# A change to a kernel

A Trainium2 kernel in raw Bass. Each change is traced through the code before it is run; then its result is given, and at the end why.

## The inputs

From the reference program:

~~~python
D_MODEL = 1024
BATCH = 1
SEQ = 512
DEPTH = 1
HEAD_DIM = 64
FOX_HEADS = 8
SB_HEADS = 4
POOL_GROUPS = 4
POOL_WINDOWS = (2, 4, 8, 16)
POOL_GROUP_DIM = 64
FOX_W = FOX_HEADS * HEAD_DIM
SB_W = SB_HEADS * HEAD_DIM
POOL_W = POOL_GROUPS * POOL_GROUP_DIM
D_MIX = FOX_W + POOL_W + SB_W
Q_BLOCK = 128
EPS = 1e-6
NEG = -1e30
IN_SPLITS = (
    FOX_W, FOX_W, FOX_W, FOX_W,
    FOX_HEADS,
    POOL_W, POOL_W,
    SB_W, SB_W, SB_W, SB_W,
)
D_IN = sum(IN_SPLITS)
DEPTH_2 = 2
N_A_LAYERS = DEPTH_2 // 2
N_B_LAYERS = DEPTH_2 - N_A_LAYERS
M_HEADS = 4
M_DV = D_MODEL // M_HEADS
M_DK = M_DV // 2
M_CHUNK = 64
GATE_CAP = 15.0
M_QK_W = M_HEADS * M_DK
M_V_W = M_HEADS * M_DV
M_IN_COLS = 2 * M_QK_W + 2 * M_V_W + 2 * M_HEADS
M_SPLITS = [M_QK_W, 2 * M_QK_W, 2 * M_QK_W + M_V_W, 2 * M_QK_W + 2 * M_V_W, 2 * M_QK_W + 2 * M_V_W + M_HEADS]
A_HEAD_DIM = 64
A_Q_HEADS = D_MODEL // A_HEAD_DIM
A_KV_HEADS = 4
A_GROUP = A_Q_HEADS // A_KV_HEADS
WINDOW = 128
PLE_DIM = 256
def setup_inputs(seed=0):
    out = dict(first_inputs(seed))
    for name, value in second_inputs(seed + 1).items():
        if name != "x":
            out[name + "_2"] = value
    return out
def setup_inputs(seed=0):
    import zlib
    import numpy as np
    out = dict(_drawn_inputs(seed))
    spreads = {}
    factors = {'norm_g': 4.388,
     'q_norm_g': 31.036,
     'k_norm_g': 26.308,
     'pool_scale': 22.882,
     'a_b_igate_2': 200.0,
     'a_head_norm_g_2': 200.0,
     'kv_b_2': 8.0,
     'b_b_q_2': 47.857,
     'b_sinks_2': 8.0,
     'b_b_o_2': 4.247,
     'ple_b_gate_2': 8.0,
     'a_b_fgate_2': 8.0}
    for name, (base, spread) in spreads.items():
        noise = np.random.default_rng([zlib.crc32(name.encode()), seed]).standard_normal(out[name].shape)
        drawn = base * np.exp(spread * noise) if base else spread * noise
        out[name] = __import__('jax').numpy.asarray(drawn.astype(out[name].dtype))
    for name, factor in factors.items():
        out[name] = (out[name] * factor).astype(out[name].dtype)
    return out
~~~

## The kernel

This version passes the check below. Parts that the changes do not touch are left out, as marked.

~~~python
from contextlib import ExitStack
import numpy as np
import concourse.bass as bass
from concourse import mybir
F32 = mybir.dt.float32
F32R = mybir.dt.float32r
I32 = mybir.dt.int32
BF16 = mybir.dt.bfloat16
ACT = mybir.ActivationFunctionType
ALU = mybir.AluOpType
P = 128
T = 512
NT = T // P
D = 1024
KD = D // P
D_FF = 4 * D
HALF_FF = D_FF // 2 // P
HD = 64
FOX_HEADS, SB_HEADS, POOL_GROUPS = 8, 4, 4
M_HEADS, M_DK, M_DV = 4, 128, 256
Q_HEADS = 16
POOL_WINDOWS = (2, 4, 8, 16)
PAD = POOL_WINDOWS[-1]
ROPE_DIM, ROPE_THETA = 16, 500000.0
ROPE_APART = 32
ALPHA = float((2 * 2) ** 0.25)
EPS, LN_EPS, CAP = 1e-6, 1e-5, 15.0
QK_SCALE = HD ** -0.5
NEG = -1e30
RAW_SLOTS, W_SLOTS = 2, 4
X_PARTS = 4
# ... lines 32 to 47 stand in the diff
PHASES += [(n.format(1), t, b, e) for n, t, b, e in _MLP]
class Phase:
    def __init__(self, first, tiles, per_tile, act_before, dve_before, reader):
        self.first, self.tiles, self.per_tile, self.reader = first, tiles, per_tile, reader
        self.blocks = int(tiles * per_tile)
        self.last = first + self.blocks
        self.act_before, self.dve_before = act_before, dve_before
        self.before = act_before if reader == "act" else dve_before
        self.bank_read = {}
def plan():
    out, block, act, dve, held = {}, 0, 0, 0, {}
    for name, tiles, per_tile, reader in PHASES:
        ph = out[name] = Phase(block, tiles, per_tile, act, dve, reader)
        ph.bank_read = dict(held)
        banks = VALUE_BANKS.get(name, [i % ACC for i in range(tiles)])
# ... lines 63 to 68 left out
PLAN, N_BLOCKS = plan()
def constant_columns():
# ... lines 71 to 81 left out
    count = np.minimum(np.arange(PAD)[None, None, :] + 1.0, window[:, :, None])
# ... lines 83 to 95 left out
    at, cols = {}, []
    for name, a in parts.items():
        a = np.asarray(a, np.float32)
        at[name] = (sum(x.shape[1] for x in cols), a.shape[1])
        cols.append(a)
    return at, np.ascontiguousarray(np.concatenate(cols, 1))
CONST_AT, CONSTANTS = constant_columns()
# ... lines 103 to 112 left out
def grouped(eng, n, step, group=4):
    full = n // group
# ... lines 115 to 128 left out
def build(nc, x, weights, constants, params, positions, ple_in, out):
    with ExitStack() as ctx:
        def sb(name, shape, dt=F32, where=None):
            if where is None:
                return ctx.enter_context(nc.sbuf_tensor(name, shape, dt, side="right"))
            return where.enter_context(nc.sbuf_tensor(name, shape, dt, side="left"))
        def sem(name):
            return ctx.enter_context(nc.semaphore(name))
        X = sb("X", [P, KD, T])
        A_hi = sb("A_hi", [P, KD, T], F32R, ctx)
        A_lo = sb("A_lo", [P, KD, T], F32R, ctx)
        W_raw = sb("W_raw", [P, RAW_SLOTS, KD * P])
        W_hi = sb("W_hi", [P, W_SLOTS, KD * P], F32R, ctx)
        W_lo = sb("W_lo", [P, W_SLOTS, KD * P], F32R, ctx)
        CONST = sb("CONST", [P, CONSTANTS.shape[1]])
        PARAM = sb("PARAM", [P, N_PARAMS])
# ... lines 145 to 149 left out
        SMALL = sb("SMALL", [P, 64])
# ... lines 151 to 158 left out
        with ExitStack() as part:
# ... lines 160 to 170 left out
            with ExitStack() as sub:
# ... lines 172 to 175 left out
                PR, PT = sb("PR", [P, 2, T], F32, sub), sb("PT", [P, 4, T], F32, sub)
# ... lines 177 to 186 left out
        with ExitStack() as part:
            MQK = sb("MQK", [P, 8, T], F32, part)
            V2 = sb("V2", [P, NT, M_HEADS, M_DV + 1], F32, part)
            with ExitStack() as sub:
                X1_hi, X1_lo = sb("X1_hi", [P, T], F32R, sub), sb("X1_lo", [P, T], F32R, sub)
            O2 = sb("O2", [P, 8, T], F32, part)
            MCOL = sb("MCOL", [P, NT, 2, M_HEADS], F32, part)
            DEC = sb("DEC", [P, M_HEADS, PACKED], F32, part)
            STATS = sb("STATS", [P, M_HEADS, NT, 6], F32, part)
# ... lines 196 to 201 stand in the diff
                SELECT_B = sb("SELECT_B", [68, M_HEADS * P], BF16, sub)
        with ExitStack() as part:
            QK3 = sb("QK3", [P, 10, T], F32, part)
            V3 = sb("V3", [P, NT, 2, P], F32, part)
            RAWQ = sb("RAWQ", [P, 2, T], F32, part)
# ... lines 207 to 220 left out
        PS = ctx.enter_context(nc.psum_tensor("PS", [P, 8, T], F32))
        def const(name, width=None, row=slice(None), skip=0):
            at, full = CONST_AT[name]
            return CONST[row, at + skip:at + skip + (width or full)]
        def param(name, i=0, rows=slice(None)):
            at = PARAM_AT[name][0]
            return PARAM[rows, at + i:at + i + 1]
# ... lines 228 to 232 left out
        w_hi, w_lo = sem("w_hi"), sem("w_lo")
        raw_hi, raw_lo = sem("raw_hi"), sem("raw_lo")
        block_done = sem("block_done")
        sums_read = {"act": sem("sums_read_act"), "dve": sem("sums_read_dve")}
        by_act, by_dve = sums_read["act"], sums_read["dve"]
        a_hi, a_lo = sem("a_hi"), sem("a_lo")
# ... lines 239 to 241 left out
        stats_done, mean_ready = sem("stats_done"), sem("mean_ready")
        var_ready, sd_ready = sem("var_ready"), sem("sd_ready")
        rstd_cols, rstd_ready = sem("rstd_cols"), sem("rstd_ready")
        mean_cols, mean_held, tokens_summed = sem("mean_cols"), sem("mean_held"), sem("tokens_summed")
# ... lines 246 to 252 stand in the diff
        ones_set = sem("ones_set")
        rows_zeroed = sem("rows_zeroed")
        mix_ready = sem("mix_ready")
        gated = sem("gated")
# ... lines 257 to 259 left out
        qk_sq, qk_lo, qk_ms, qk_sd, qk_normed = (sem("qk_" + n) for n in ("sq", "lo", "ms", "sd", "normed"))
        sb_att_later = sem("sb_att_later")
        head_mean_in, minus_in = sem("head_mean_in"), sem("minus_in")
        fox_soft, fox_rows, fox_gates_in = sem("fox_soft"), sem("fox_rows"), sem("fox_gates_in")
# ... lines 264 to 269 stand in the diff
            sem("m_" + n) for n in ("spread", "dec", "scored", "w", "weighed", "var", "sd", "normed", "turned"))
        m_scaled = sem("m_scaled")
        late_gates = sem("late_gates")
        x1_hi, x1_lo = sem("x1_hi"), sem("x1_lo")
        half_gated, half_embedded = sem("half_gated"), sem("half_embedded")
        HALVES, HALF_BANKS = (slice(0, 2 * P), slice(2 * P, T)), (3, 5)
# ... lines 276 to 322 left out
        def packed_scores(h, j=None, skip=0):
            banks = PS[:, 3:6, :] if h % 2 == 0 else PS[:, 0:3, :]
# ... lines 325 to 328 left out
        def packed(buffer, slot, j=None, skip=0, width=None):
# ... lines 330 to 365 left out
        A_STAGE = {n: i for i, n in enumerate(["norm", "mixed1", "x1", "mixed2", "ln0", "ln1", "ple0", "mixed3",
# ... lines 367 to 415 left out
        def _(pe):
            def product(phase, hi, lo, ready, ready_at, beside=None, woven=False,
                        between=None, by_halves=False, apart=False, order=range(KD)):
                ph = PLAN[phase]
                per = max(1, int(ph.per_tile))
                def bank_free(i):
                    if i in ph.bank_read:
                        reader, count = ph.bank_read[i]
                        pe.wait_ge(sums_read[reader], count)
                def low_products(k):
# ... lines 426 to 430 left out
                    for i in range(WOVEN):
                        slot = (ph.first + i) % W_SLOTS
                        done = pe.matmul(PS[:, i, :], W_hi[:, slot, k * P:k * P + P], moving, start=False,
# ... lines 434 to 436 left out
                def weave():
# ... lines 438 to 457 left out
                    if apart:
                        pe.wait_ge(a_lo, ready_at + KD)
                def tile_by_halves(j):
                    slot = (ph.first + j) % W_SLOTS
                    pe.wait_ge(sums_read[ph.reader], ph.before + j - ACC + 1)
                    pe.wait_ge(w_lo, ph.first + j + 1)
                    for half, bank in zip(HALVES, HALF_BANKS):
                        for k in range(KD):
# ... lines 466 to 468 left out
                            done = pe.matmul(PS[:, bank, half], W_hi[:, slot, w], lo[:, k, half], start=False,
                                             stop=k == KD - 1)
                        done.then_inc(half_gated if half is HALVES[0] else block_done, 1)
                def tile(i, j):
# ... lines 473 to 484 left out
                    else:
                        pe.wait_ge(sums_read[ph.reader], ph.before + i - ACC + 1)
                    for b in range(per):
                        slot = (ph.first + j * per + b) % W_SLOTS
                        pe.wait_ge(w_lo, i * per + (ph.first + b + 1))
                        for count, k in enumerate(order):
# ... lines 491 to 495 left out
                            first, last = at == 0, at == per * KD - 1
                            pe.matmul(PS[:, bank, :], W_hi[:, slot, w], hi[:, kk, :], start=first, stop=False)
                            pe.matmul(PS[:, bank, :], W_lo[:, slot, w], hi[:, kk, :], start=False, stop=False)
                            done = pe.matmul(PS[:, bank, :], W_hi[:, slot, w], lo[:, kk, :], start=False, stop=last)
                        done.then_inc(block_done, 1)
                    if beside and not early(i, 1):
                        beside(i - 1)
                grouped(pe, ph.tiles, tile, ACC)
                if beside:
# ... lines 505 to 511 stand in the diff
                    w = slice(k % 2 * T, k % 2 * T + T)
                    if k == 0 and banks[t] in ph.bank_read:
                        reader, count = ph.bank_read[banks[t]]
                        pe.wait_ge(sums_read[reader], count)
                    out = PS[:, banks[t], :]
                    pe.matmul(out, A_hi[:, k, tokens], W_hi[:, slot, w], start=k == 0, stop=False)
                    pe.matmul(out, A_hi[:, k, tokens], W_lo[:, slot, w], start=False, stop=False)
                    return pe.matmul(out, A_lo[:, k, tokens], W_hi[:, slot, w], start=False, stop=k == KD - 1)
                for b in range(ph.tiles - 1):
                    pe.wait_ge(w_lo, ph.first + b + 1)
                    for k in (2 * b, 2 * b + 1):
# ... lines 523 to 534 stand in the diff
                    slot, tokens = (ph.first + b) % W_SLOTS, slice(t * P, t * P + P)
                    w = slice(k % 4 * 2 * P, (k % 4 + 1) * 2 * P)
                    out = PS[:, banks[t // 2], t % 2 * 2 * P:(t % 2 + 1) * 2 * P]
                    first, last = k == 0 and t % 2 == 0, k == KD - 1
                    pe.matmul(out, B_hi[:, k, tokens], W_hi[:, slot, w], start=first, stop=False, skip_group_check=True)
                    pe.matmul(out, B_hi[:, k, tokens], W_lo[:, slot, w], start=False, stop=False, skip_group_check=True)
                    return pe.matmul(out, B_lo[:, k, tokens], W_hi[:, slot, w], start=False, stop=last,
                                     skip_group_check=True)
                pe.wait_ge(w_lo, ph.first + 1)
                for t in range(NT):
                    for k in range(4):
                        done = multiply(0, t, k)
                done.then_inc(block_done, 1)
                between()
                pe.wait_ge(w_lo, ph.first + 2)
                for t in range(NT):
                    for k in range(4, KD):
                        done = multiply(1, t, k)
                    if t == 1:
                        done.then_inc(v3_summed, 1)
                done.then_inc(block_done, 1)
# ... lines 556 to 572 left out
            def raw_product():
# ... lines 574 to 577 left out
                def low_weights(k):
                    if k == 0:
                        pe.wait_ge(w_lo, 1)
# ... lines 581 to 608 left out
                for i in range(1, ph.tiles):
# ... lines 610 to 613 left out
                    for k in range(KD):
# ... lines 615 to 618 left out
                        done = pe.matmul(PS[:, bank, :], W_lo[:, slot, w], R_hi[:, k, :], start=False, stop=k == KD - 1)
# ... lines 620 to 774 left out
            def late_tile(i, bank, tiles=range(KD)):
# ... lines 776 to 778 left out
                for k in tiles:
# ... lines 780 to 782 left out
                    done = pe.matmul(PS[:, bank, :], W_hi[:, slot, w], A_lo[:, k, :], start=False, stop=k == KD - 1)
# ... lines 784 to 790 left out
            def stick_breaking():
                def scores(c):
# ... lines 793 to 801 left out
                    for j in range(NT):
                        for h in (2 * c, 2 * c + 1):
                            mm = pe.matmul(packed_scores(h, j)[:, 0:P], IDENT_B[:], BEFORE_B[:], start=False, stop=True,
                                           skip_group_check=True)
                    mm.then_inc(sb_scored, 1)
                def sums(h):
                    def add(part, j):
                        moving = packed(part, h % 2, j)
                        mm = pe.matmul(packed_scores(h, j), MINUS_R[:, 0, :], moving, start=False, stop=True,
                                       skip_group_check=True)
# ... lines 812 to 844 left out
                pe.wait_ge(by_act, late + 4)
# ... lines 846 to 852 left out
                sums(2)
                sums(3)
                pe.wait_ge(by_act, late + 6)
                pool_product(1)
# ... lines 857 to 862 stand in the diff
                                          ROWS[:, r * 3, t * P:t * P + P], const("ident", M_HEADS, slice(0, M_HEADS)))
                mm.then_inc(m_cols_turned, 1)
            def spread_maxima(h):
                if h == 0:
                    pe.wait_ge(m_rows, 2)
                if h == 1:
                    pe.wait_ge(m_cols, 1)
                if h >= 2:
                    pe.wait_ge(m_dec, h - 1)
                plain = spread_bank(h)
                for bank in (plain, plain + 1):
                    pe.matmul(PS[:, bank, :], SELECT_B[:, h * P:h * P + P], PARTS_B[:], start=True, stop=True)
                for t in range(NT):
                    mm = pe.matmul(PS[:, plain + 1, t * P:t * P + P], IDENT_B[:], PAST_B[:], start=False,
                                   stop=True, skip_group_check=True)
                mm.then_inc(m_spread, 1)
            def matrix_memory():
                def scores(h):
                    if h >= 2:
                        pe.wait_ge(m_w, h)
                    for j in (1, 3, 2, 0):
                        if h == 0 and j == 0:
                            pe.wait_ge(by_act, PLAN["out2"].act_before)
# ... lines 886 to 900 left out
                for h in range(M_HEADS):
                    if h + 1 < M_HEADS:
                        scores(h + 1)
                    else:
                        pe.wait_ge(m_w, M_HEADS)
# ... lines 906 to 936 left out
            def from_a(phase, stage, beside=None, woven=False, between=None, by_halves=False, apart=False, order=range(KD)):
                product(phase, A_hi, A_lo, a_lo, KD * A_STAGE[stage], beside=beside, woven=woven,
                        between=between, by_halves=by_halves, apart=apart, order=order)
            def from_embedded(phase, beside=None, woven=False):
                product(phase, B_hi, B_lo, a_lo, KD * A_STAGE["ple0"], beside=beside, woven=woven)
            def project(l, half, i, k):
                ph = PLAN[f"proj{l}" + half]
                slot, bank = ph.first % W_SLOTS, PROJECTION_BANKS[i]
                if k == 0:
                    if i == 0:
                        pe.wait_ge(p_lo, l + 1)
                        pe.wait_ge(w_lo, ph.first + 1)
                    if bank in ph.bank_read:
                        reader, count = ph.bank_read[bank]
                        pe.wait_ge(sums_read[reader], count)
# ... lines 952 to 955 left out
                if k == 1:
                    mm.then_inc(block_done if i == ph.tiles - 1 else proj_part, 1)
# ... lines 958 to 965 left out
            from_a("sbfg1", "norm", lambda i: [head_norm(i), head_norm(i + 1)] if i in (0, 2, 4, 6) else None)
            pe.wait_ge(qk_normed, 8)
            value_product("v1", v1_summed)
            pe.wait_ge(fox_gates_in, 96)
            pe.wait_ge(qk_normed, 8)
            pe.wait_ge(by_act, PLAN["v1"].before)
            forgetting_attention()
# ... lines 973 to 988 stand in the diff
            between_tiles = {1: (4, 5), 3: (6, 7)}
            from_a("out2", "mixed2", woven=True,
                   between=lambda k: [turn_memory(f) for f in between_tiles.get(k, ())])
            layer_stats(0)
            mlp(0)
            embed(0)
            from_embedded("rope3", woven=True)
# ... lines 996 to 1001 left out
        def _(act):
            own = Own(act, act_own)
            held, tables = [0], [8]
            def sums(phase, step):
                ph = PLAN[phase]
                def tile(i, j):
                    act.wait_ge(block_done, (i + 1) * int(ph.per_tile) + ph.first)
                    step(i, PS[:, j % ACC, :], ph.before + i)
                grouped(act, ph.tiles, tile, ACC)
            def split(source, k, stage, ready, at):
                act.wait_ge(ready, at)
                act.activation(A_hi[:, k, :], source, ACT.Copy).then_inc(a_hi, 1)
# ... lines 1014 to 1030 left out
            def first_norm():
# ... lines 1032 to 1034 left out
                for k in range(KD):
                    if k % (KD // X_PARTS) == 0:
                        act.wait_ge(x_in[k // (KD // X_PARTS)], 16)
                    act.activation(R_hi[:, k, :], X[:, k, :], ACT.Identity, scale=param("norm_g", k)).then_inc(raw_hi, 1)
# ... lines 1039 to 1086 left out
            def token_values(phase, finished, dst):
                ph = PLAN[phase]
                for t in range(NT):
                    if t < NT - 1:
                        act.wait_ge(finished, t + 1)
                    else:
                        act.wait_ge(block_done, ph.last)
                    groups = dst(t).shape[1]
                    act.activation(dst(t), PS[:, VALUE_BANKS[phase][t], :].rearrange("p (g c) -> p g c", g=groups),
                                   ACT.Copy).then_inc(by_act, 1)
# ... lines 1097 to 1174 left out
            def stick_breaking():
# ... lines 1176 to 1181 left out
                def softplus_pair(c):
# ... lines 1183 to 1191 left out
                    for h in (2 * c, 2 * c + 1):
                        z = packed(ATT, h % 2)
                        act.activation(z, z, ACT.Ln, bias=1.0).then_inc(sb_soft, 1)
                def softplus_hi(h):
                    act.wait_ge(sb_sp1, h + 1)
                    act.activation(packed(SP_hi, h % 2), packed(ATT, h % 2), ACT.Copy).then_inc(sb_sp_hi, 1)
                def late_gate_in(at, i, gates):
                    ph = PLAN["late1"]
                    act.wait_ge(block_done, ph.first + at + i + 1)
                    act.activation(G1[:, gates + i, :], PS[:, (6, 7)[(i + at // 4) % 2], :], ACT.Copy).then_inc(by_act, 1)
                def late_silu(at, gates):
                    act.wait_ge(by_act, PLAN["late1"].before + at + 2)
# ... lines 1204 to 1229 left out
                for k, count in ((7, 6), (4, 7), (5, 8)):
                    split(mixed1(k), k, 1, mix_ready, KD + count)
            def late_value(i):
                ph = PLAN["late1"]
# ... lines 1234 to 1243 stand in the diff
                log_one_plus_exp(MG[fg, 0, :], MG[fg, 2, :]).then_inc(m_soft, 1)
                act.wait_ge(m_log_f, 1)
                act.activation(ROWS[:, 3, :], MG[fg, 1, :], ACT.Copy).then_inc(m_shifted, 1)
            def memory_columns():
                act.wait_ge(m_cols_turned, 1)
                cols = PS[:, 6, 0:NT * 2 * M_HEADS].rearrange("p (t r h) -> p t r h", t=NT, r=2)
                act.activation(MCOL[:, :, 0, :], cols[:, :, 0, :], ACT.Copy)
                act.activation(MCOL[:, :, 1, :], cols[:, :, 1, :], ACT.Exp, scale=-2.0).then_inc(m_cols, 1)
                act.wait_ge(m_cols, 1)
            def decays(heads):
                for h in heads:
                    act.wait_ge(m_spread, h + 1)
                    plain = spread_bank(h)
                    for j in range(NT):
                        u = MCOL[:, j, 0, h:h + 1]
                        if j + 1 < NT:
                            act.activation(packed(DEC, h, j, P), PS[:, plain, (j + 1) * P:T], ACT.Exp, bias=u)
                        last = act.activation(packed(DEC, h, j, 0, P), PS[:, plain + 1, j * P:j * P + P], ACT.Exp, bias=u)
                    last.then_inc(m_dec, 1)
            def matrix_memory():
                load_table(ACT.Sqrt)
                def normed(h, half):
# ... lines 1266 to 1269 left out
                    for i in (2 * half, 2 * half + 1):
                        act.activation(H2F[:, h, i, :], memory_out(h, i), ACT.Identity,
                                       scale=SMALL[:, 12 + 4 * h + i:13 + 4 * h + i],
                                       bias=SMALL[:, 48 + i:49 + i]).then_inc(m_normed, 1)
# ... lines 1274 to 1286 left out
            def squares(phase, n, ple=None):
# ... lines 1288 to 1291 left out
                for i in range(KD):
                    if ple is not None and i == 4:
                        act.wait_ge(ple_got, 16 * (ple + 1))
                        act.activation(P_hi[:], RELU[:], ACT.Copy).then_inc(p_hi, 1)
# ... lines 1296 to 1299 left out
            def layer_norm(n, g, b, stage):
# ... lines 1301 to 1313 left out
                for k in range(KD):
                    act.wait_ge(normed, KD * n + k + 1)
                    act.activation(A_hi[:, k, :], X[:, k, :], ACT.Identity, scale=param(g, k), bias=param(b, k)).then_inc(a_hi, 1)
                    act.activation(X[:, k, :] if k else PS[:, 5, :], X[:, k, :], ACT.Identity, scale=param(g, k),
                                   bias=param(b, k)).then_inc(x_ready, 1)
                    if k == 3:
                        act.activation(X[:, 0, :], X[:, 0, :], ACT.Identity, scale=param(g, 0),
                                       bias=param(b, 0)).then_inc(x_home, 1)
# ... lines 1322 to 1342 left out
            def embed(l):
                layer_norm(2 * l + 1, f"mlp_g{l}", f"mlp_b{l}", f"ln{2 * l + 1}")
                def embedded_split(i):
                    act.wait_ge(by_dve, PLAN["gate0"].before + i + 1)
                    act.activation(B_hi[:, i, :], X[:, i, :], ACT.Copy).then_inc(a_hi, 1)
                def gate(i, bank, at):
                    act.activation(bank, bank, ACT.Sigmoid, bias=param(f"ple_b{l}", i)).then_inc(gate_open, 1)
# ... lines 1350 to 1358 left out
                for i in range(KD - 1):
                    act.wait_ge(block_done, ph.first + i + 1)
# ... lines 1361 to 1363 left out
                act.wait_ge(block_done, ph.last)
                gate(KD - 1, PS[:, HALF_BANKS[1], HALVES[1]], None)
            def rope(i, bank, at):
                if i >= 2:
                    act.wait_ge(roped, i - 1)
                for to in range(0, P, ROPE_APART):
                    rows, swapped = slice(to, to + ROPE_APART), slice(to ^ ROPE_APART, (to ^ ROPE_APART) + ROPE_APART)
                    last = act.activation(PS[rows, 4 + i % 2, :], bank[swapped], ACT.Identity,
                                          bias=param("b_rope", i, swapped))
                last.then_inc(rope_swapped, 1)
                act.activation(RAWQ[:, i % 2, :], bank, ACT.Identity, bias=param("b_rope", i)).then_inc(by_act, 1)
# ... lines 1375 to 1378 left out
            act.wait_ge(by_act, PLAN["v1"].before)
# ... lines 1380 to 1394 left out
            act.wait_ge(by_dve, PLAN["out1"].before + 1)
            act.activation(X1_hi[:], X[:, 0, :], ACT.Copy).then_inc(x1_hi, 1)
            act.wait_ge(block_done, PLAN["out1"].last)
            for k in [*range(1, KD), 0]:
# ... lines 1399 to 1419 stand in the diff
            squares("out2", 0, 0)
            layer_norm(0, "mix_g0", "mix_b0", "ln0")
            mlp(0)
            embed(0)
# ... lines 1424 to 1432 left out
        def _(dve):
            own = Own(dve, dve_own)
            def low_part(k, stage_at, source, count=None):
                dve.wait_ge(a_hi, (k if count is None else count) + (stage_at + 1))
                dve.tensor_tensor(A_lo[:, k, :], source, A_hi[:, k, :].bitcast(F32), ALU.subtract).then_inc(a_lo, 1)
# ... lines 1438 to 1701 left out
                dve.tensor_scalar(PX[:, c, PAD:], PS[:, 7 - c, :], param("pool_scale", c), None,
                                  ALU.mult).then_inc(pool_read, 1)
# ... lines 1704 to 1723 left out
                    dve.scalar_tensor_tensor(out=mixed1(4 + c), in0=PS[:, 7 - c, :], scalar=param("pool_scale", c),
                                             in1=G1[:, 4 + c, :], op0=ALU.mult, op1=ALU.mult).then_inc(mix_ready, 1)
# ... lines 1726 to 1816 left out
            def mlp(l):
                for half, letter in enumerate("ab"):
                    base, ph = HALF_FF * (2 * l + half), PLAN[f"up{l}{letter}"]
                    def tile(i, j):
                        slot = j % 2
                        dve.wait_ge(by_act, i + (ph.before + 1))
# ... lines 1823 to 1833 left out
            def embedded_low(k):
                dve.wait_ge(a_hi, KD * A_STAGE["ple0"] + k + 1)
                dve.tensor_tensor(B_lo[:, k, :], X[:, k, :], B_hi[:, k, :].bitcast(F32), ALU.subtract).then_inc(a_lo, 1)
            def embed(l):
                def embed_tile(i, bank, tokens, count):
                    dve.wait_ge(gate_open, count)
                    dve.tensor_tensor(bank, bank, projection(i)[:, tokens], ALU.mult).then_inc(gated, 1)
                    dve.wait_ge(gated, count)
                    return dve.tensor_tensor(X[:, i, tokens], X[:, i, tokens], bank, ALU.add)
                for i in range(KD - l):
                    embed_tile(i, PS[:, i % ACC, :], slice(0, T), KD * l + i + 1).then_inc(by_dve, 1)
                    if l == 0 and i == WOVEN - 1:
                        for k in range(WOVEN):
                            embedded_low(k)
                    elif l == 0 and i >= WOVEN:
                        embedded_low(i)
                if l == 1:
                    embed_tile(KD - 1, PS[:, HALF_BANKS[0], HALVES[0]], HALVES[0], 2 * KD).then_inc(half_embedded, 1)
# ... lines 1852 to 1857 stand in the diff
                dve.tensor_scalar(MG[:, 2, :], MG[:, 1, :], CAP, None, ALU.mult).then_inc(m_capped, 1)
                dve.wait_ge(m_soft, 1)
                dve.scalar_tensor_tensor(out=MG[fg, 1, :], in0=MG[fg, 2, :], scalar=0.0, in1=MG[fg, 0, :], op0=ALU.min,
                                         op1=ALU.subtract).then_inc(m_log_f, 1)
                dve.wait_ge(m_shifted, 1)
                own(running_sum(ROWS[:, 1, :], ROWS[:, 3, :]))
                own.wait()
                own(dve.tensor_tensor(ROWS[:, 0, :], MG[0:M_HEADS, 2, :], ROWS[:, 1, :], ALU.subtract))
                own.wait()
                own(dve.tensor_tensor_scan(ROWS[:, 2, :], ROWS[:, 0, :], ROWS[:, 0, :], 0.0, ALU.max, ALU.max))
                own.wait()
                dve.tensor_tensor(ROWS[:, 3, :], ROWS[:, 1, :], ROWS[:, 2, :], ALU.add).then_inc(m_rows, 1)
                own(dve.tensor_copy(PARTS_B[0:M_HEADS, :], ROWS[:, 2, :]))
                own.wait()
                own(dve.tensor_tensor(REST[fg, :], ROWS[:, 2, :], PARTS_B[0:M_HEADS, :], ALU.subtract))
                own.wait()
                own(dve.tensor_copy(PARTS_B[fg, :], REST[fg, :]))
                own(dve.memset(V2[:, :, :, M_DV:M_DV + 1], 1.0))
                own.wait()
                dve.tensor_tensor(PARTS_B[64:64 + M_HEADS, :], REST[fg, :], PARTS_B[fg, :], ALU.subtract).then_inc(m_rows, 1)
# ... lines 1878 to 1950 left out
            def copy_constants():
                dve.wait_ge(c_rest, 16)
                dve.tensor_copy(HEAD_MEAN_R[:], const("head_mean")).then_inc(head_mean_in, 1)
                dve.tensor_copy(MINUS_R[:, 0, :], const("minus_later"))
                dve.tensor_copy(MINUS_R[:, 1, :], const("minus_one")).then_inc(minus_in, 1)
                dve.tensor_copy(IDENT_B[:], const("ident"))
# ... lines 1957 to 1974 left out
            for count, k in enumerate([*range(1, KD), 0]):
                dve.wait_ge(a_hi, KD * A_STAGE["x1"] + count + 1)
                dve.tensor_tensor(A_lo[:, k, :], X[:, k, :], A_hi[:, k, :].bitcast(F32), ALU.subtract).then_inc(a_lo, 1)
# ... lines 1978 to 1993 left out
def _blocks(w):
    k, m = w.shape
    if m % P:
        w = np.concatenate([w, np.zeros((k, P - m % P), w.dtype)], 1)
        m = w.shape[1]
    return w.reshape(k // D, KD, P, m // P, P).transpose(3, 0, 2, 1, 4).reshape(-1, P, D)
# ... lines 2000 to 2005 stand in the diff
    a = {k: np.asarray(v) for k, v in a.items()}
    wi = a["w_in"][0]
# ... lines 2008 to 2024 stand in the diff
        proj = w.transpose(2, 1, 3, 0, 4).reshape(2, P, D)
        yield proj[0:1]
        up, down = a["mlp_w_up_2"][l], a["mlp_w_down_2"][l]
        half = D_FF // 2
        for s in (0, half):
            yield _blocks(up[:, s:s + half])
            yield _blocks(down[s:s + half])
        yield proj[1:2]
        yield _blocks(a["ple_w_gate_2"][l])
    stream += list(mlp(0))
    stream += [_blocks(w) for w in (a["kv_w_2"][:, k_rope], a["b_w_q_2"][0][:, q_rope])]
    stream += [_token_blocks(a["kv_w_2"][:, 256:512]), _blocks(a["b_w_o_2"][0][q_cols])]
    stream += list(mlp(1))
    def col(v, at=0):
# ... lines 2039 to 2046 stand in the diff
        pool[r, g // 2, r] = a["w_pool"][0, g]
    sinks = np.broadcast_to(a["b_sinks_2"][0][np.array(Q_ORDER)][None, :], (P, Q_HEADS))
    parts = {
# ... lines 2050 to 2056 stand in the diff
        "w_pool": pool.reshape(P, -1),
    }
    for l in range(2):
        parts[f"mix_g{l}"] = _columns(a["mix_ln_g_2"][l])
        parts[f"mix_b{l}"] = _columns(a["mix_ln_b_2"][l])
        parts[f"mlp_g{l}"] = _columns(a["mlp_ln_g_2"][l])
        parts[f"mlp_b{l}"] = _columns(a["mlp_ln_b_2"][l])
# ... lines 2064 to 2084 left out
~~~

## The check

Each version is built for the chip and then run in the instruction-level simulator with its race detector on. The run must end, and the outputs must be finite and agree with the reference within bounds. A version can fail by a data race, a semaphore race, a deadlock, NaN or inf, wrong values, a read of memory that it has not written, or a refusal by the build. The simulator fills memory that was never written with NaN and refuses most reads of bytes that still belong to an earlier tile. The race detector takes semaphore waits and drains, with what follows from them, as order. Queue order serves between TensorE's matmuls and transposes, except in the row-tile case below; on another engine it does not order a compute instruction's write after an earlier compute instruction's read, whatever the distance. It also counts as data races, when nothing orders them, two engines on one PSUM bank and 32-partition quadrant, reads included; two matmuls from different row tiles of one tiling mode into one bank and quadrant; and two Pool instructions in which different Q7 cores both read or both write the same 16 partitions, the cores being counted from each operand's start partition. A wait on an engine's compute instruction covers its earlier compute instructions. Most reads of SBUF or PSUM bytes last written under another tensor's name are refused, padding included.

## Change 1, to the kernel above

~~~diff
--- before.py
+++ after.py
@@ -32,16 +32,17 @@
 WOVEN = 3
 ACC = 4
 PROJECTION_BANKS = (0, 1, 3, 7)
-VALUE_BANKS = {"v1": (4, 5, 6, 7), "v2a": (1, 2, 3, 0), "v2b": (4, 5, 6, 7), "v3": (6, 7)}
+VALUE_BANKS = {"v1": (4, 5, 6, 7), "v2g": (4, 5, 6, 7), "v2a": (0, 1, 2, 3), "v2c": (6, 7), "v3": (6, 7)}
 VALUE_BANKS.update({f"proj{l}{half}": PROJECTION_BANKS for l in range(2) for half in "ab"})
 PACKED_AT = {0: 0, 1: T, 3: T + 3 * P, 2: 2 * T}
 PACKED = 2 * T + 2 * P
+NARROW_TILES, NARROW_WIDTH = 3, 2 * P + 8
 OUT1_ORDER = (0, 1, 2, 3, 6, 7, 4, 5)
 _MLP = [("proj{0}a", 4, 0.25, "act"), ("up{0}a", 16, 1, "act"), ("down{0}a", 8, 2, "dve"), ("up{0}b", 16, 1, "act"),
         ("down{0}b", 8, 2, "dve"), ("proj{0}b", 4, 0.25, "act"), ("gate{0}", 8, 1, "dve")]
 PHASES = [("qk1", 8, 1, "dve"), ("sbfg1", 11, 1, "act"), ("v1", 4, 1, "act"),
           ("late1", 6, 1, "act"), ("out1", 8, 1, "dve"),
-          ("qk2", 9, 1, "act"), ("v2a", 4, 1, "act"), ("v2b", 4, 1, "act"), ("o2", 8, 1, "act"),
+          ("v2g", 4, 0.75, "act"), ("v2a", 4, 1, "act"), ("v2c", 2, 1, "act"), ("qk2", 8, 1, "act"), ("o2", 8, 1, "act"),
           ("out2", 8, 1, "dve")]
 PHASES += [(n.format(0), t, b, e) for n, t, b, e in _MLP]
 PHASES += [("rope3", 10, 1, "act"), ("v3", 2, 1, "dve"), ("out3", 8, 1, "dve")]
@@ -196,6 +197,7 @@
             AGGR = sb("AGGR", [P, M_HEADS, NT, 2], F32, part)
             with ExitStack() as sub:
                 MG = sb("MG", [36, 3, T], F32, sub)
+                GATES = sb("GATES", [P, 2, NT, P // NT], F32, sub)
                 ROWS = sb("ROWS", [M_HEADS, 4, T], F32, sub)
                 REST = sb("REST", [36, T], F32, sub)
                 PARTS_B = sb("PARTS_B", [68, T], BF16, sub)
@@ -246,7 +248,7 @@
         centred, normed, x_ready, x_home = sem("centred"), sem("normed"), sem("x_ready"), sem("x_home")
         act_own, dve_own = sem("act_own"), sem("dve_own")
         turned = sem("turned")
-        v1_summed, v2a_summed, v2b_summed = sem("v1_summed"), sem("v2a_summed"), sem("v2b_summed")
+        v1_summed, v2g_summed, v2a_summed, v2c_summed = (sem(n + "_summed") for n in ("v1", "v2g", "v2a", "v2c"))
         v3_summed = sem("v3_summed")
         v_ready = sem("v_ready")
         zeroed, hold_set = sem("zeroed"), sem("hold_set")
@@ -264,6 +266,7 @@
         pooled, pool_done, pool_read = sem("pooled"), sem("pool_done"), sem("pool_read")
         sb_scored, sb_soft, sb_sp1, sb_sp_hi, sb_sp_lo, sb_summed, sb_att, sb_weighed = (
             sem("sb_" + n) for n in ("scored", "soft", "sp1", "sp_hi", "sp_lo", "summed", "att", "weighed"))
+        m_cleared, m_gates_turned, m_gates_taken = (sem("m_" + n) for n in ("cleared", "gates_turned", "gates_taken"))
         m_tanh, m_capped, m_soft, m_log_f, m_shifted, m_rows, m_cols_turned, m_cols = (
             sem("m_" + n) for n in ("tanh", "capped", "soft", "log_f", "shifted", "rows", "cols_turned", "cols"))
         m_spread, m_dec, m_scored, m_w, m_weighed, m_var, m_sd, m_normed, m_turned = (
@@ -505,7 +508,7 @@
                     beside(ph.tiles - 1)
             def beside_bank(i):
                 return 4 + i % 2
-            def value_product(phase, finished):
+            def value_product(phase, finished, between=None):
                 ph, banks = PLAN[phase], VALUE_BANKS[phase]
                 def multiply(b, t, k):
                     slot, tokens = (ph.first + b) % W_SLOTS, slice(t * P, t * P + P)
@@ -523,12 +526,73 @@
                         for t in range(NT):
                             done = multiply(b, t, k)
                     done.then_inc(block_done, 1)
+                    if between and b == 0:
+                        between()
                 b = ph.tiles - 1
                 pe.wait_ge(w_lo, ph.first + b + 1)
                 for t in range(NT):
                     for k in (2 * b, 2 * b + 1):
                         done = multiply(b, t, k)
                     done.then_inc(block_done if t == NT - 1 else finished, 1)
+            def memory_values_and_gates():
+                ph, stage_at = PLAN["v2g"], KD * A_STAGE["x1"]
+                def multiply(k, t):
+                    slot, tokens = (ph.first + k // NARROW_TILES) % W_SLOTS, slice(t * P, t * P + P)
+                    w = slice(k % NARROW_TILES * NARROW_WIDTH, (k % NARROW_TILES + 1) * NARROW_WIDTH)
+                    bank = VALUE_BANKS["v2g"][t]
+                    if k == 0:
+                        reader, count = ph.bank_read[bank]
+                        pe.wait_ge(sums_read[reader], count)
+                    hi, lo = (A_hi[:, k, tokens], A_lo[:, k, tokens]) if k else (X1_hi[:, tokens], X1_lo[:, tokens])
+                    out = PS[:, bank, 0:NARROW_WIDTH]
+                    pe.matmul(out, hi, W_hi[:, slot, w], start=k == 0, stop=False)
+                    pe.matmul(out, hi, W_lo[:, slot, w], start=False, stop=False)
+                    return pe.matmul(out, lo, W_hi[:, slot, w], start=False, stop=k == KD - 1)
+                for k in range(KD):
+                    if k:
+                        pe.wait_ge(a_lo, stage_at + k)
+                    else:
+                        pe.wait_ge(x1_lo, 1)
+                    if k % NARROW_TILES == 0:
+                        pe.wait_ge(w_lo, ph.first + k // NARROW_TILES + 1)
+                    if k // NARROW_TILES == KD // NARROW_TILES:
+                        continue
+                    for t in range(NT):
+                        done = multiply(k, t)
+                    if k % NARROW_TILES == NARROW_TILES - 1:
+                        done.then_inc(block_done, 1)
+                for t in range(NT):
+                    for k in range(KD // NARROW_TILES * NARROW_TILES, KD):
+                        done = multiply(k, t)
+                    done.then_inc(block_done if t == NT - 1 else v2g_summed, 1)
+                pe.wait_ge(a_lo, stage_at + KD)
+            def turn_memory_gates():
+                pe.wait_ge(by_act, PLAN["v2g"].before + NT)
+                for r in range(2):
+                    mm = pe.transpose(PS[:, 4, r * P:r * P + P], GATES[:, r].rearrange("p t c -> p (t c)"), const("ident"))
+                mm.then_inc(m_gates_turned, 1)
+            def memory_values():
+                ph, banks = PLAN["v2c"], VALUE_BANKS["v2c"]
+                def multiply(b, t, k):
+                    slot, tokens = (ph.first + b) % W_SLOTS, slice(t * P, t * P + P)
+                    w = slice(k % 4 * 2 * P, (k % 4 + 1) * 2 * P)
+                    out = PS[:, banks[t // 2], t % 2 * 2 * P:(t % 2 + 1) * 2 * P]
+                    first, last = k == 0 and t % 2 == 0, k == KD - 1
+                    pe.matmul(out, A_hi[:, k, tokens], W_hi[:, slot, w], start=first, stop=False, skip_group_check=True)
+                    pe.matmul(out, A_hi[:, k, tokens], W_lo[:, slot, w], start=False, stop=False, skip_group_check=True)
+                    return pe.matmul(out, A_lo[:, k, tokens], W_hi[:, slot, w], start=False, stop=last,
+                                     skip_group_check=True)
+                for b in range(ph.tiles):
+                    pe.wait_ge(w_lo, ph.first + b + 1)
+                    for t in range(NT):
+                        if b == 0 and t % 2 == 0:
+                            reader, count = ph.bank_read[banks[t // 2]]
+                            pe.wait_ge(sums_read[reader], count)
+                        for k in range(4 * b, 4 * b + 4):
+                            done = multiply(b, t, k)
+                        if b and t == 1:
+                            done.then_inc(v2c_summed, 1)
+                    done.then_inc(block_done, 1)
             def window_values(between):
                 ph, banks = PLAN["v3"], VALUE_BANKS["v3"]
                 def multiply(b, t, k):
@@ -857,6 +921,7 @@
                 weigh(1)
             def memory_columns():
                 pe.wait_ge(m_rows, 1)
+                pe.wait_ge(by_act, PLAN["v2c"].before + 2)
                 for t in range(NT):
                     for r in range(2):
                         mm = pe.transpose(PS[:, 6, (t * 2 + r) * M_HEADS:(t * 2 + r + 1) * M_HEADS],
@@ -973,16 +1038,17 @@
             stick_breaking()
             from_a("out1", "mixed1", order=OUT1_ORDER)
             def decays_beside(i):
-                if i == 5:
+                if i == 2:
                     memory_columns()
-                if i in (6, 8):
-                    spread_maxima(i - 6)
-                    spread_maxima(i - 5)
-            from_a("qk2", "x1", decays_beside, woven=True, apart=True)
-            value_product("v2a", v2a_summed)
+                if i in (4, 6):
+                    spread_maxima(i - 4)
+                    spread_maxima(i - 3)
+            memory_values_and_gates()
+            value_product("v2a", v2a_summed, turn_memory_gates)
+            memory_values()
+            from_a("qk2", "x1", decays_beside)
+            from_a("o2", "x1")
             pe.wait_ge(m_dec, M_HEADS)
-            value_product("v2b", v2b_summed)
-            from_a("o2", "x1")
             pe.wait_ge(by_act, PLAN["o2"].before + KD - 1)
             matrix_memory()
             pe.wait_ge(mix_ready, 2 * KD + 2)
@@ -1234,10 +1300,27 @@
                 act.wait_ge(qk_ms, 8)
                 act.wait_ge(block_done, ph.first + i + 1)
                 act.activation(SQ[:, i, :], PS[:, (SPREAD_BANK, 2)[i], :], ACT.Copy).then_inc(by_act, 1)
-            def memory_gates_in(bank):
-                act.activation(MG[:, 0, :], bank[0:36], ACT.Identity, bias=param("b_gates", 0, slice(0, 36))).then_inc(by_act, 1)
+            def memory_values_and_gates():
+                ph = PLAN["v2g"]
+                act.wait_ge(m_cleared, 1)
+                for t in range(NT):
+                    if t < NT - 1:
+                        act.wait_ge(v2g_summed, t + 1)
+                    else:
+                        act.wait_ge(block_done, ph.last)
+                    bank = VALUE_BANKS["v2g"][t]
+                    act.activation(V2[:, t, M_HEADS - 1, 0:M_DV], PS[:, bank, 0:M_DV], ACT.Copy)
+                    act.activation(GATES[:, :, t, 0:M_HEADS], PS[:, bank, M_DV:M_DV + 2 * M_HEADS].rearrange("p (r h) -> p r h", r=2),
+                                   ACT.Copy).then_inc(by_act, 1)
+            def memory_gates_in():
+                act.wait_ge(m_gates_turned, 1)
+                for t in range(NT):
+                    rows, tokens = slice(t * P // NT, t * P // NT + M_HEADS), slice(t * P, t * P + P)
+                    for r in range(2):
+                        act.activation(MG[32 * r:32 * r + M_HEADS, 0, tokens], PS[rows, 4, r * P:r * P + P], ACT.Identity,
+                                       bias=param("b_gates", r, rows)).then_inc(m_gates_taken, 1)
             def memory_gates():
-                act.wait_ge(by_act, PLAN["qk2"].act_before + 1)
+                act.wait_ge(m_gates_taken, 2 * NT)
                 act.activation(MG[:, 1, :], MG[:, 0, :], ACT.Tanh, scale=1.0 / CAP).then_inc(m_tanh, 1)
                 act.wait_ge(m_capped, 1)
                 fg = slice(32, 32 + M_HEADS)
@@ -1399,21 +1482,25 @@
                 split(X[:, k, :], k, 2, by_dve, PLAN["out1"].before + k + 1)
             qk_into = into(lambda i: MQK[:, 2 * i if i < M_HEADS else 2 * (i - M_HEADS) + 1, :], ACT.Copy)
             def gates_qk(i, bank, at):
-                if i == 0:
-                    memory_gates_in(bank)
+                qk_into(i, bank, at)
+                if i == 3:
+                    memory_columns()
+                if i == 5:
+                    decays((0, 1))
+                if i == 7:
+                    decays((2, 3))
+            memory_values_and_gates()
+            memory_gates_in()
+            memory_gates()
+            token_values("v2a", v2a_summed, lambda t: V2[:, t, 0:2, 0:M_DV])
+            for g in range(2):
+                if g == 0:
+                    act.wait_ge(v2c_summed, 1)
                 else:
-                    qk_into(i - 1, bank, at)
-                if i == WOVEN - 1:
-                    memory_gates()
-                if i == 6:
-                    memory_columns()
-                if i == 7:
-                    decays((0, 1))
-                if i == 8:
-                    decays((2, 3))
+                    act.wait_ge(block_done, PLAN["v2c"].last)
+                act.activation(V2[:, 2 * g:2 * g + 2, 2, 0:M_DV],
+                               PS[:, VALUE_BANKS["v2c"][g], :].rearrange("p (t c) -> p t c", t=2), ACT.Copy).then_inc(by_act, 1)
             sums("qk2", gates_qk)
-            for phase, finished, heads in (("v2a", v2a_summed, slice(0, 2)), ("v2b", v2b_summed, slice(2, 4))):
-                token_values(phase, finished, lambda t: V2[:, t, heads, 0:M_DV])
             sums("o2", into(lambda i: O2[:, i, :], ACT.Sigmoid))
             matrix_memory()
             act.wait_ge(m_weighed, NT * M_HEADS)
@@ -1852,6 +1939,8 @@
                     embed_tile(KD - 1, PS[:, HALF_BANKS[1], HALVES[1]], HALVES[1], 2 * KD + 1).then_inc(by_dve, 1)
             def memory_gates():
                 fg = slice(32, 32 + M_HEADS)
+                dve.memset(GATES[:], 0.0)
+                dve.memset(MG[:, 0, :], 0.0).then_inc(m_cleared, 1)
                 own(dve.memset(PARTS_B[:], 0.0))
                 own(dve.tensor_scalar(SELECT_B[:], const("select", row=slice(0, 68)), -1.0, None, ALU.mult))
                 dve.wait_ge(m_tanh, 1)
@@ -2000,6 +2089,11 @@
 def _token_blocks(w):
     k = D // w.shape[1]
     return w.reshape(KD // k, k, P, D // k).transpose(0, 2, 1, 3).reshape(KD // k, P, D)
+def _narrow_blocks(w):
+    full = np.zeros((NARROW_TILES * NARROW_TILES * P, NARROW_WIDTH), w.dtype)
+    full[:D] = w
+    full = full.reshape(NARROW_TILES, NARROW_TILES, P, NARROW_WIDTH).transpose(0, 2, 1, 3).reshape(NARROW_TILES, P, -1)
+    return np.concatenate([full, np.zeros((NARROW_TILES, P, D - full.shape[2]), w.dtype)], 2)
 def _columns(v):
     return np.asarray(v).reshape(-1, P).T
 def lay_out(a):
@@ -2008,17 +2102,15 @@
     edges = np.cumsum([0, 512, 512, 512, 512, 8, 256, 256, 256, 256, 256, 256])
     fq, fk, fv, fg, ff, px, pg, sq, sk, sv, sg = (wi[:, s:e] for s, e in zip(edges[:-1], edges[1:]))
     wm = a["a_w_in_2"][0]
-    gates2 = np.zeros((D, P), wm.dtype)
-    gates2[:, 0:4] = wm[:, 3072:3076]
-    gates2[:, 32:36] = wm[:, 3076:3080]
     q_cols = np.concatenate([np.arange(h * HD, h * HD + HD) for h in Q_ORDER])
     half, rest = ROPE_DIM // 2, ROPE_DIM + ROPE_APART - ROPE_DIM // 2
     in_head = np.concatenate([np.arange(0, half), np.arange(ROPE_DIM, rest), np.arange(half, ROPE_DIM), np.arange(rest, HD)])
     q_rope = np.concatenate([h * HD + in_head for h in Q_ORDER])
     k_rope = np.concatenate([h * HD + in_head for h in range(256 // HD)])
     stream = [_blocks(w) for w in (fq, fk, ff, sq, sk, px, fg)] + [_token_blocks(fv)]
-    stream += [_blocks(w) for w in (sv, sg, pg, a["w_out"][0], gates2, wm[:, 0:1024])]
-    stream += [_token_blocks(wm[:, 1024:1536]), _token_blocks(wm[:, 1536:2048])]
+    stream += [_blocks(w) for w in (sv, sg, pg, a["w_out"][0])]
+    stream += [_narrow_blocks(np.concatenate([wm[:, 1792:2048], wm[:, 3072:3080]], 1)), _token_blocks(wm[:, 1024:1536])]
+    stream += [_token_blocks(wm[:, 1536:1792]), _blocks(wm[:, 0:1024])]
     stream += [_blocks(w) for w in (wm[:, 2048:3072], a["a_w_out_2"][0])]
     def mlp(l):
         w = a["ple_w_proj_2"][l].reshape(2, P, 2, 4, P)
@@ -2039,8 +2131,7 @@
         c = np.zeros((P, 1), np.float32)
         c[at:at + v.size, 0] = v
         return c
-    b_gates = col(a["a_b_igate_2"][0])
-    b_gates[32:36, 0] = a["a_b_fgate_2"][0]
+    b_gates = [sum(col(a[n][0], t * P // NT) for t in range(NT)) for n in ("a_b_igate_2", "a_b_fgate_2")]
     pool = np.zeros((P, 2, P), np.float32)
     for g in range(POOL_GROUPS):
         r = slice(g % 2 * HD, g % 2 * HD + HD)
@@ -2050,7 +2141,7 @@
         "norm_g": _columns(a["norm_g"]), "b_f": col(a["b_f"][0]),
         "q_norm_g": np.concatenate([a["q_norm_g"][0]] * 2)[:, None],
         "k_norm_g": np.concatenate([a["k_norm_g"][0]] * 2)[:, None],
-        "pool_scale": _columns(a["pool_scale"]), "b_gates": np.concatenate([b_gates, b_gates], 1),
+        "pool_scale": _columns(a["pool_scale"]), "b_gates": np.concatenate(b_gates, 1),
         "head_g": _columns(a["a_head_norm_g_2"]),
         "b_rope": _columns(np.concatenate([a["kv_b_2"][k_rope], a["b_b_q_2"][0][q_rope]])),
         "b_v": np.broadcast_to(a["kv_b_2"][256:512][None, :], (P, 2 * P)), "sinks": sinks, "b_o": _columns(a["b_b_o_2"]),
~~~

### Trace

1. Hunks in diff order.
- Constants: `VALUE_BANKS` gains v2g (4–7) and v2c (6, 7), and v2a becomes (0–3). `NARROW_TILES` is 3 and `NARROW_WIDTH` 264. `PHASES` now runs v2g, v2a, v2c, qk2 (8 tiles), o2.
- SBUF: `GATES` [128, 2, 4, 32] F32 (1024 bytes a partition) sits between `MG` and `ROWS`.
- Semaphores: v2g/v2a/v2c `_summed`, and `m_cleared`, `m_gates_turned`, `m_gates_taken`.
- PE: `value_product` gains `between`; `memory_values_and_gates`, `turn_memory_gates` (bank 4) and `memory_values` are new; `memory_columns` gains a wait; the call order and the `decays_beside` indices change.
- ACT: new v2g and v2c evacuations, `memory_gates_in` by quadrant, new order.
- DVE: memsets of `GATES` and `MG[:, 0, :]`.
- Host: `_narrow_blocks`, a new stream order, `b_gates` columns.

2. Do block counts match the stream? v2g is int(4·0.75)=3, v2a 4, v2c 2, qk2 8: 17. The host yields 3 narrow, 8/2=4, 8/4=2 and 8 blocks, in that order. The old total was 9+4+4=17, so later block numbers stay put.

3. Narrow layout. 1152 rows reshape to (3, 3, 128, 264), transpose to (3, 128, 3, 264), and 792 columns are padded to 1024. PE reads block k//3 at columns k%3·264: k=0 gives 0:264, k=5 gives block 1 at 528:792, k=7 gives block 2 at 264:528. Columns 1792:2048 are value head 3, and 3072:3080 are four input and four forget gates. ACT reads 0:256 into `V2[:, t, 3]` and 256:264 as (r h). Heads 0,1 come from v2a and head 2 from v2c, so all four are written.

4. v2g loop. k=0 waits `x1_lo` 1 and uses `X1_hi`/`X1_lo`. k=1..7 wait `a_lo` stage_at+k; the DVE order is [1..7, 0], so count k means chunk k is ready. Block increments: k=2 and k=5 give one each. For k=6 and 7 the waits run and `continue` skips the multiply; the final loop does both per t, three times incrementing `v2g_summed` and last `block_done`. That is three block increments, agreeing with `ph.last`. Chunk 0 of `A_hi`/`A_lo` is first used by v2a, after `pe.wait_ge(a_lo, stage_at + KD)`.

5. Are banks 4–7 free when v2g starts? `ph.bank_read[bank]` is indexed without a guard; v1 used those four banks, but the lines filling `held` are left out. Stick breaking and the pool also used banks 4–7. Their results become mixed1, and out1 on PE contracts all eight mixed1 tiles before v2g is issued, so the reads that made those tiles are complete.

6. `m_cleared`. The DVE memsets `GATES`, then `MG[:, 0, :]` with the increment; waiting on the second covers the first. ACT waits before writing `GATES` or `MG`. Could DVE be stuck behind ACT? The x1 splits on ACT precede this wait in the code and feed DVE's x1 loop; the DVE call site itself is left out. Nothing printed makes the memset depend on v2g.

7. ACT tile t reads its bank twice and increments `by_act` on the second read, which covers the first: four in all. `turn_memory_gates` waits v2g.before+4, covering bank 4's reads and all writes of `GATES`. The padding columns 4..31 hold the memset zeros under the same name, so the transpose reads no unwritten byte.

8. Transpose geometry. Partition t·32+c, column p of region r holds gate c of token t·128+p. ACT reads rows 32t..32t+4, columns r·128.., and writes `MG[32r:32r+4, 0, t·128..]`. For t=3, r=1: rows 96:100 to 32:36, tokens 384:512. The bias uses the same rows; the host sum places the four values at 0, 32, 64, 96 in column r. All starts are quadrant multiples, and input and output lie in different quadrants just as in `rope`. Eight increments meet the `2 * NT` wait. Rows 4–31 of the 36-row Tanh are memset zeros.

9. Bank 4 has two transposes into disjoint columns. The Trainium skill's PSUM page states that packing several such transposes into one bank is fine because nothing accumulates. While ACT reads bank 4, PE works on v2a in banks 0–3, then v2c in 6 and 7.

10. v2a. `between()` fires after block 0's increment; its wait depends only on ACT finishing v2g, which does not need v2a. No cycle. `token_values` gives four increments. Banks 0–3 were last read by DVE for out1, whose completion the x1 splits already imply.

11. v2c. Only t=0 and t=2 at k=0 start; t=1 then finds its columns' bits cleared and overwrites, as the skill's PSUM page says of a shared bank. Bank 6's products all finish at b=1, t=1, where `v2c_summed` rises; ACT reads bank 6 while PE writes bank 7. Bank 7 is read at `ph.last`. The view (t c) fits `V2[:, 2g:2g+2, 2, 0:256]`. Two by_act increments match two tiles.

12. qk2 has 8 tiles where it had 9. `grouped` computes `n // group` = 2 for both, so the full-group count is unchanged. Gates tile gone, `qk_into(i)` fills rows 0,2,4,6,1,3,5,7 in eight increments. The removed `woven`/`apart` call carried X1 waits; v2g now has the one on `x1_lo`, and `a_lo` has reached stage_at+8.

13. Interlock in qk2. PE calls `beside(i-1)` no later than after tile i. ACT stops after tile 3 for `m_cols_turned`; PE does `beside(2)` after tile 3. It needs `m_rows` 1, from the gate chain earlier on ACT, and v2c's two reads, also earlier. ACT stops after tile 5 for `m_spread` 1,2; `beside(4)` follows tile 5 and needs `m_cols`, given after tile 3. After tile 7, `beside(6)` needs `m_dec` 1 and 2, given after tile 5. The chain advances each time.

14. Bank reuse by the spreads: `spread_bank` is left out. For banks 4–7, `memory_columns` on PE has waited for v2c's reads, `m_rows` 2 follows from `m_gates_taken` (bank 4 read), and `m_cols` guards bank 6 from h=1 on. If h=0 touched bank 6 it would meet the column copy, but that pairing existed before and the change does not alter it.

15. o2 now runs before `pe.wait_ge(m_dec, M_HEADS)`, in banks 0–3 under qk2's counts. The wait still precedes `matrix_memory`, and `o2.before + 7` covers every `V2` and `MQK` copy on ACT. The ones column of `V2` precedes the second `m_rows` increment, which PE awaited.

16. Reused bytes. `V2` is written earlier than before, but only after v2g sums, which follow the whole of out1 and so the layer-one consumers. `O2` overlaps X1's released bytes; it is written after o2 products, later than v2g's reads of X1. Space in the part that holds `GATES` grows 1024 bytes; the total cannot be formed from the printed lines.

17. Weighing: no fault was found in the printed lines. The riskiest access is the transpose into bank 4 with the padded `GATES`; `pe.wait_ge(by_act, PLAN["v2g"].before + NT)` and ACT's `m_cleared` wait close it. The residue is unseen: waits in omitted DVE code on qk2 counts, `held`, and space. The forecast is a pass.

Verdict before the run: it passes the check (chance of passing: 77 in 100).

### Result

The version passed the check. It also gave the right result on a Trainium2 chip.

## Why change 1 passed

A near version failed with a data race:

~~~text
PsumBankConflict: PSUM bank conflict (core 0): PE WRITE(PS) and the earlier Activation READ(PS) both use PSUM bank 6, partitions 0-31, and nothing orders them: the earlier instruction is Activation instruction #206 and engine PE is only synchronized with Activation instructions through #205.
Prior Instruction I-7733 : ACT Activation wait:S[v2c_summed]>=1 out=[dt.float32@V2_set+514:[[4112, 128], [1028, 2], [1, 256]]] in=[dt.float32@PS_set+3072:[[4096, 128], [1, 512]], 0, 1, 0] func=ActivationFunctionType.Copy  update:S[sums_read_act]++1
[cut]
~~~

From that version to this one:

~~~diff
--- before.py
+++ after.py
@@ -922,4 +922,5 @@
             def memory_columns():
                 pe.wait_ge(m_rows, 1)
+                pe.wait_ge(by_act, PLAN["v2c"].before + 2)
                 for t in range(NT):
                     for r in range(2):
~~~

The change puts v2c in `VALUE_BANKS` (6, 7), so ACT now reads bank 6 shortly before `memory_columns` on PE transposes into that bank.

The PE wait `m_rows` 1 does not cover that read. Its chain runs through ACT's `memory_gates_in()` and `memory_gates()`, which stand before `token_values("v2a", ...)` and the v2c copies in ACT's order.

`decays_beside(2)` comes after tile 3 of qk2, whose own waits likely reach only v2a's last read of banks 0–3; the lines filling `held` are left out.

The line that closes it is `pe.wait_ge(by_act, PLAN["v2c"].before + 2)`. Both v2c copies increment `by_act`, so it covers the reads of banks 6 and 7.

The near version lacks exactly that line. Its message names ACT instruction #206, which waits on `v2c_summed` and writes `V2` at offset 514 = 2·257, the head-2 copy of g = 0. PE was synchronized only through #205, likely v2a's last copy. The part of the message shown gives no id for the PE write; the repairing wait stands at the head of `memory_columns`, directly before its transposes into `PS[:, 6, ...]`, and it removes the fault.

The deciding rule is in the skill page on PSUM and in the check: two engines on one bank and quadrant need an order.

The trace in hindsight. Steps 13 and 14 decided it: they place `memory_columns` after tile 3 and cite its wait for v2c's reads. They do not say that `m_rows` alone would miss those reads. Step 17 names bank 4 as the riskiest access; the near run broke on bank 6.

Step 8 is false: "input and output lie in different quadrants just as in `rope`". Of the eight copies, t=0, r=0 (0 to 0) and t=1, r=1 (32 to 32) stay in one quadrant; `rope` always changes it.

Steps 5, 6, 14 and 16 rest partly on left-out lines: `held`, the DVE call site, `spread_bank`, the space total. The pass settles these doubts for the simulator and the separate chip run gave right values. Bank 6 at h=0 in step 14 was a guess that the race detector did not confirm.

To carry over. When a change reorders phases so that a PSUM bank gets a new last reader, check that the next writer's waits reach that reader's increment: a semaphore raised through earlier instructions of the same engine does not cover its later reads.
